# A change to a kernel

A Trainium2 kernel in raw Bass. Each change is traced through the code before it is run; then its result is given, and at the end why.

## The inputs

From the reference program:

~~~python
D_MODEL = 1024
BATCH = 1
SEQ = 1024
DEPTH = 2
GRID_W = 64
CTX_LEN = 256
N_EVEN = (DEPTH + 1) // 2
N_ODD = DEPTH // 2
EPS = 1e-6
CHUNK = 128
A_WIDTH = D_MODEL // 2
A_GROUPS = 4
A_GROUP_W = A_WIDTH // A_GROUPS
B_WIDTH = D_MODEL // 2
B_CH = 16
B_GROUPS = B_WIDTH // B_CH
B_STATE = 64
EVEN_IN = 3 * A_WIDTH + 2 * B_WIDTH
EVEN_MIX = A_WIDTH + B_WIDTH
HEAD_DIM = 128
N_Q = D_MODEL // HEAD_DIM
N_KV = 2
Q_PER_KV = N_Q // N_KV
C_WIDTH = N_Q * HEAD_DIM
KV_WIDTH = N_KV * HEAD_DIM
ODD_IN = 2 * C_WIDTH + 2 * KV_WIDTH
Q_BLOCK = 128
ROPE_THETA = 10000.0
ROPE_PAIRS = HEAD_DIM // 4
kernel_name = "hybrid_gmlp_s5_gqa_prefix_trunk"
~~~

The reference program's inputs, by name, type and shape:

~~~text
x: float32 [1, 1024, 1024]
c: float32 [1, 1024]
ctx: float32 [1, 256, 1024]
c_ctx: float32 [1024]
norm_g: float32 [2, 1024]
w_mod: float32 [2, 1024, 3072]
b_mod: float32 [2, 3072]
we_in: float32 [1, 1024, 2560]
we_out: float32 [1, 1024, 1024]
gm_v_g: float32 [1, 512]
gm_w_s: float32 [1, 4, 128, 128]
gm_b_s: float32 [1, 4, 128]
s5_lam_re: float32 [1, 2, 32, 64]
s5_lam_im: float32 [1, 2, 32, 64]
s5_log_dt: float32 [1, 2, 32]
s5_b_re: float32 [1, 2, 32, 64, 16]
s5_b_im: float32 [1, 2, 32, 64, 16]
s5_c_re: float32 [1, 2, 32, 16, 64]
s5_c_im: float32 [1, 2, 32, 16, 64]
s5_d: float32 [1, 512]
s5_w_glu: float32 [1, 512, 512]
s5_b_glu: float32 [1, 512]
wo_in: float32 [1, 1024, 2560]
wo_out: float32 [1, 1024, 1024]
q_norm_g: float32 [1, 128]
k_norm_g: float32 [1, 128]
final_g: float32 [1024]
~~~

## The kernel

This version passes the check below. Parts that the changes do not touch are left out, as marked.

~~~python
import math
from contextlib import ExitStack
import numpy as np
from concourse import mybir
F32 = mybir.dt.float32
F32R = mybir.dt.float32r
I32 = mybir.dt.int32
ACT = mybir.ActivationFunctionType
ALU = mybir.AluOpType
AX = mybir.AxisListType
P = 128
D = 1024
KT = D // P
NCTX, SEQ = 256, 1024
TOK = NCTX + SEQ
CT, LT = NCTX // P, SEQ // P
TT = CT + LT
EPS = 1e-6
# ... lines 19 to 21 left out
G = 32
HC = 16
NS = 64
# ... lines 25 to 30 left out
SLOT = 4096
NSLOT = 3
QC = 256
# ... lines 34 to 42 stand in the diff
            return es.enter_context(nc.sbuf_tensor(name, [P, n], dt))
        def sem(name):
            return es.enter_context(nc.semaphore(name))
        bop_d = nc.dram_tensor("bop_scratch", (2, P, 2, 16, P), F32, kind="Internal").ap()
        ct_d = nc.dram_tensor("cop_t_scratch", (4, P, 3, 8, P), F32, kind="Internal").ap()
        gate_d = nc.dram_tensor("gate_scratch", (LT, NKV, P, HPK, P), F32, kind="Internal").ap()
        x1_d = nc.dram_tensor("x1_scratch", (SEQ, D), F32, kind="Internal").ap()
        def region(name, n, *layouts):
            got = []
            for i, parts in enumerate(layouts):
# ... lines 53 to 65 left out
        RC, c_lo, Vh, ot_hi_c = region("region_c", 10240, [("c_lo", 0, 10240)], [("v_hi", 0, 2560), ("ot_hi_c", 6144, 3072)])
# ... lines 67 to 70 left out
        shared = sb("shared", 3072)
        ident = sb("ident", P)
        small = sb("small", 336)
        L8 = sb("lam8", P)
        rt = sb("rec_tmp", P)
        ps = es.enter_context(nc.psum_tensor("ps", [P, 8, 512], F32))
# ... lines 77 to 85 left out
        NCOL = 84
        colv = sm(NCOL)
# ... lines 88 to 96 left out
        epsc, onec = sm(1), sm(1)
# ... lines 98 to 114 left out
        Kraw = RB[:, 0:2560].rearrange("p (t f) -> p t f", f=256)
        gst = RB[:, 0:1024].rearrange("p (a n) -> p a n", a=2)
# ... lines 117 to 126 stand in the diff
        Yl = RC[:, 0:4096].rearrange("p (g s c) -> p g s c", s=CH, c=HC)
        Yc = RC[:, 4096:8192].rearrange("p (g s c) -> p g s c", s=CH, c=HC)
        hperm = RC[:, 8192:10240].rearrange("p (k t) -> p k t", t=NCTX)
        mixT = RC[:, :].rearrange("p (k t) -> p k t", t=TOK)
        qTh, qTl = (q.rearrange("p (i h q) -> p i h q", i=2, q=P) for q in (qTh, qTl))
        nm = nm.rearrange("p (i n) -> p i n", i=2)
        PF = [RC[:, a:a + 512] for a in (2560, 9216, 9728)] + [gst[:, 0], gst[:, 1]]
        Vl, Vh = (q.rearrange("p (t f) -> p t f", f=256) for q in (Vl, Vh))
        psum_p = RC[:, 3072:4096].rearrange("p (i n) -> p i n", i=2)
        GR = RC[:, 4096:4608]
        gbuf = RC[:, 5120:6144].rearrange("p (i n) -> p i n", i=2)
        OTh = [(ot_hi_a[:, D * t:D * t + D] if t < 5 else ot_hi_c[:, D * (t - 5):D * (t - 4)]).rearrange("p (h q) -> p h q", q=P)
               for t in range(LT)]
        fjunk = RC[:, 0:1024]
        zt = RA[:, 5120:7168].rearrange("p (a n) -> p a n", a=8)
        braw = RD[:, 0:1024].rearrange("p (r g h) -> p r g h", r=2, h=HC)
        cltmp = RD[:, 0:576].rearrange("p (g k o) -> p g k o", g=4, o=HC)
        BB = RD[:, 1024:2048].rearrange("p (r g h) -> p r g h", r=2, h=HC)
        Cx = RD[:, 2048:3072].rearrange("p (r g h) -> p r g h", r=2, h=HC)
# ... lines 146 to 161 left out
        shc = cutter(shared, 3072)
        lamr, lami, ldt = shc(G), shc(G), shc(G)
        s5t = [shc(G) for _ in range(24)]
        ki, kj = shc(G).bitcast(I32), shc(G).bitcast(I32)
        LP = shc(9 * 64).rearrange("p (k r g) -> p k r g", r=2, g=G)
        LPc = shc(9 * 64).rearrange("p (k r g) -> p k r g", r=2, g=G)
        LPb = shc(8 * 64).rearrange("p (k r g) -> p k r g", r=2, g=G)
        gtb = shared[:, 0:2048].rearrange("p (c f) -> p c f", c=2)
        wsT = shared[:, 2048:2560].rearrange("p (g q) -> p g q", g=4)
        bsb = shared[:, 2560:3072]
        fgb = shared[:, 1024:2048]
        qjunk = shared[:, 2304:2560]
        qss, qms, qrs = (shared[:, 2048 + 84 * i:2132 + 84 * i] for i in range(3))
        s_ld_const, s_ld_par, s_ld_b, s_ld_v, s_ld_ws, s_ld_bs = (
# ... lines 176 to 193 stand in the diff
            sem("vn_ok"), sem("vg_ok"), sem("bl_ok"), sem("bl_tr"), sem("bl_ev"), sem("cl_ok"))
        s_cop_out, s_k_mm, s_k_ev, s_t_in, s_t_out, s_par_dead = (
            sem("cop_out"), sem("k_mm"), sem("k_ev"), sem("t_in"), sem("t_out"), sem("par_dead"))
        s_hperm_ok, s_xs_mm, s_xs_eva, s_xs_evd, s_ws_tr, s_ws_ev = (
            sem("hperm_ok"), sem("xs_mm"), sem("xs_eva"), sem("xs_evd"), sem("ws_tr"), sem("ws_ev"))
        s_u_tr, s_u_ev, s_b_mm, s_b_evf, s_b_evb, s_gt_tr = (
            sem("u_tr"), sem("u_ev"), sem("b_mm"), sem("b_evf"), sem("b_evb"), sem("gt_tr"))
        s_gt_ev, s_rec, s_rec_ok, s_f_mm, s_f_ev, s_ga_ok = (
            sem("gt_ev"), sem("rec"), sem("rec_ok"), sem("f_mm"), sem("f_ev"), sem("ga_ok"))
        s_gm_mm, s_gm_ok, s_hn_f, s_hn_b, s_c_mm, s_c_ev = (
            sem("gm_mm"), sem("gm_ok"), sem("hn_f"), sem("hn_b"), sem("c_mm"), sem("c_ev"))
        s_y1_tr, s_y1_eva, s_y1_evd, s_y2_tr, s_y2_eva, s_y2_evd = (
            sem("y1_tr"), sem("y1_eva"), sem("y1_evd"), sem("y2_tr"), sem("y2_eva"), sem("y2_evd"))
        s_glu_mm, s_glu_sg, s_glu_ok, s_o_mm, s_o_t = (
            sem("glu_mm"), sem("glu_sg"), sem("glu_ok"), sem("o_mm"), sem("o_t"))
        s_o_ok, s_kv_mm, s_kv_ev, s_q_mm, s_q_ev, s_g_mm = (
            sem("o_ok"), sem("kv_mm"), sem("kv_ev"), sem("q_mm"), sem("q_ev"), sem("g_mm"))
        s_g_ev, s_k_ok, s_q_ok, s_kt_tr, s_kt_hi, s_kt_lo = (
            sem("g_ev"), sem("k_ok"), sem("q_ok"), sem("kt_tr"), sem("kt_hi"), sem("kt_lo"))
        s_hd_sq, s_hd_rt, s_ones = (
            sem("hd_sq"), sem("hd_rt"), sem("ones"))
        s_a_qT, s_a_qh, s_a_ql, s_a_mx, s_a_max, s_a_nt, s_a_nm = (
            sem("a_qT"), sem("a_qh"), sem("a_ql"), sem("a_mx"), sem("a_max"), sem("a_nt"), sem("a_nm"))
        s_a_ri, s_a_rt = sem("a_ri"), sem("a_rt")
        s_v_hi, s_v_lo, s_a_ph, s_a_pld, s_a_plp = (
            sem("v_hi"), sem("v_lo"), sem("a_ph"), sem("a_pld"), sem("a_plp"))
        s_a_s, s_a_p, s_a_sum, s_a_sm, s_a_gr, s_a_pv, s_a_o = (
            sem("a_s"), sem("a_p"), sem("a_sum"), sem("a_sm"), sem("a_gr"), sem("a_pv"), sem("a_o"))
        s_z_mm, s_z_t, s_z_ok, s_fin_sq, s_fin_rt, s_fin_g = (
            sem("z_mm"), sem("z_t"), sem("z_ok"), sem("fin_sq"), sem("fin_rt"), sem("fin_g"))
        s_bop_out = [sem(f"bop_out{i}") for i in range(2)]
        ld_x = [sem(f"ld_x{i}") for i in range(5)]
        w_in = [sem(f"w_in{i}") for i in range(NSLOT)]
        M = [("mod0", b) for b in range(6)] + [("mod1", b) for b in range(6)]
# ... lines 228 to 233 left out
        uses = [u for u, _ in early] + late
        slots = [i for _, i in early] + [2 - i % NSLOT for i in range(len(late))]
        place = {u: (slots[i], slots[:i].count(slots[i])) for i, u in enumerate(uses)}
        before = {u: ([None] + [w for w in uses[:i] if place[w][0] == place[u][0]])[-1] for i, u in enumerate(uses)}
        done_when = {M[m]: (s_mod_tr, m + 1) for m in range(12)}
        done_when |= {("v", 0): (s_v_mm, TT), ("xs", 0): (s_xs_mm, CH + 2), ("u", 0): (s_f_mm, 12), ("ga", 0): (s_f_mm, 24),
                      ("gb", 0): (s_f_mm, 36), ("glu", 0): (s_glu_mm, 12)}
        done_when |= {("bop", b): (s_b_mm, 16 * (b + 1)) for b in range(2)}
# ... lines 242 to 245 left out
        source = {"v": (we_in, W), "xs": (we_in, 3 * W), "u": (we_in, 0), "ga": (we_in, 2 * W), "gb": (we_in, 4 * W),
                  "mod0": (w_mod[0:1], 0), "mod1": (w_mod[1:2], 0), "out0": (we_out, 0), "out1": (wo_out, 0),
                  "kv": (wo_in, D), "q": (wo_in, 0), "gate": (wo_in, D + 512)}
# ... lines 249 to 253 left out
        def slot_raw(u):
            return slot(u)[:, 0:SLOT // 2].rearrange("p (k n) -> p k n", n=QC)
# ... lines 256 to 265 stand in the diff
            return (s_a_plp, n) if m % TT in on_pool else (s_a_pld, m + 1 - n)
        block = es.enter_context(nc.Block())
        @block.sync
        def _(sp):
            def ring_load(kind, b):
                u = (kind, b)
                if before[u]:
                    sp.wait_ge(*done_when[before[u]])
                dst = slot(u)
                if kind == "bop":
                    if b == 0:
                        sp.wait_ge(s_bop_out[0], 16 * 8)
                        sp.wait_ge(s_bop_out[1], 16 * 8)
                    src = bop_d[b].rearrange("p r g m -> p (r g m)")
                elif kind == "ct":
                    if b == 0:
                        sp.wait_ge(s_cop_out, 16 * 16)
                        sp.wait_ge(s_t_out, 16 * 4)
                    dst, src = dst[:, 0:3072], ct_d[b].rearrange("p r g m -> p (r g m)")
                elif kind == "glu":
                    dst = dst[:, 0:2048].rearrange("p (k n) -> p k n", n=512)
                    src = s5_w_glu[0].rearrange("(k p) n -> p k n", p=P)
                elif u in splits:
                    wt, a = source[kind]
                    dst = slot_raw(u)
                    src = wt[0][:, a + QC * b:a + QC * b + QC].rearrange("(k p) n -> p k n", p=P)
                else:
                    wt, a = source[kind]
                    dst = dst.rearrange("p (k n) -> p k n", n=512)
                    src = wt[0][:, a + 512 * b:a + 512 * b + 512].rearrange("(k p) n -> p k n", p=P)
                sp.dma_start(dst, src).then_inc(w_in[place[u][0]], 16)
            def token_loads(dst, name):
                sp.dma_start(dst[:, 0:CT, :], ctx_in[0].rearrange("(t p) f -> p t f", p=P)).then_inc(name[0], 16)
# ... lines 299 to 313 stand in the diff
            sp.wait_ge(s_h_tr, 24)
            sp.dma_start(dskip[0:HC].rearrange("p g h -> p (g h)"), s5_d.broadcast_to([HC, W])).then_inc(s_ld_ws, 16)
            sp.dma_start(wsraw, gm_w_s[0].rearrange("g p q -> p g q")).then_inc(s_ld_ws, 16)
            def cop_out(half):
                sp.wait_ge(s_cl_ok, half + 1)
                for q in range(2):
                    for r in range(2):
                        for d in range(2):
                            rows, k0 = slice(d * NS, (d + 1) * NS), 1 - d
                            sp.dma_start(ct_d[2 * half + q, rows, r].rearrange("p g (s o) -> p g s o", o=HC),
                                         CL[rows, r, 8 * q:8 * q + 8, k0:k0 + CH, :]).then_inc(s_cop_out, 16)
            def t_in(half):
                sp.wait_ge(s_k_ev, 4 * (half + 1))
                gs = slice(16 * half, 16 * half + 16)
                for s in range(CH):
                    rows = slice(HC * s, HC * s + HC)
                    sp.dma_start(Tsb[rows, gs, HC * s:P].rearrange("p g (k o) -> p g k o", o=HC),
                                 Kt[0:HC, :, 0:CH - s, :]).then_inc(s_t_in, 16)
                    if s:
                        sp.dma_start(Tsb[rows, gs, 0:HC * s].rearrange("p g (k o) -> p g k o", o=HC),
                                     Kt[32:32 + HC, :, 7 - s:7, :]).then_inc(s_t_in, 16)
            def t_out(half):
                sp.wait_ge(s_t_in, 16 * 15 * (half + 1))
                for q in range(2):
# ... lines 338 to 359 stand in the diff
            sp.dma_start(bsb, gm_b_s[0].rearrange("g (o q) -> o (g q)", o=1).broadcast_to([P, 512])).then_inc(s_ld_bs, 16)
            for u in uses[uses.index(("u", 0)):uses.index(("out0", 1)) + 1]:
                ring_load(*u)
            sp.wait_ge(s_y2_tr, 12)
            token_loads(x1, ld_x)
            ring_load("out0", 2)
# ... lines 366 to 368 left out
            sp.dma_start(L8[:], q_norm_g.broadcast_to([P, HD])).then_inc(s_ld_gain, 16)
            sp.dma_start(rt[:], k_norm_g.broadcast_to([P, HD])).then_inc(s_ld_gain, 16)
            ring_load("out0", 3)
            ring_load("kv", 0)
            ring_load("kv", 1)
# ... lines 374 to 379 left out
            for j in range(2 * NH):
                h, half = divmod(j, 2)
                sp.wait_ge(s_g_ev, j + 1)
                sp.dma_start(gate_d[4 * half:4 * half + 4, h // HPK, :, h % HPK, :].rearrange("b p q -> p b q"),
                             gst[:, half].rearrange("p (b q) -> p b q", q=P)).then_inc(s_gate_out[half], 16)
                if j % 4 == 3:
                    ring_load(*uses[uses.index(("gate", 3)) + j // 4])
            for half in range(2):
                sp.wait_ge(s_gate_out[half], 16 * NH)
            for i in range(2 * LT):
# ... lines 390 to 392 left out
                if i == 0:
                    sp.wait_ge(s_q_ok, 4 * LT)
                    sp.wait_ge(s_gt_ev, 6)
                    sp.dma_start(fgb, final_g.rearrange("(o f) -> o f", o=1).broadcast_to([P, D])).then_inc(s_ld_fin, 16)
# ... lines 397 to 406 left out
        def _(pool):
            g = nc.gpsimd
            n = [0]
            def step(ins):
                n[0] += 1
                ins.then_inc(s_pchain, 1)
                pool.wait_ge(s_pchain, n[0])
            pool.wait_ge(s_rs0, 1)
            for t in range(1, TT, 2):
                g.tensor_scalar(X[:, t], X[:, t], rstd[:, t:t + 1], None, ALU.mult).then_inc(s_xnp, 1)
            pool.wait_ge(s_par_ok, 1)
# ... lines 418 to 501 left out
        @block.scalar
        def _(act):
# ... lines 504 to 521 stand in the diff
                a.activation(junk, Xt, ACT.Square, accum_out=ssq[:, t:t + 1]).then_inc(done, 1)
            def weights_round(u):
                act.wait_ge(w_in[place[u][0]], 16 * (place[u][1] + 1))
                copy(slot_parts(u)[0], slot_raw(u)).then_inc(s_w_hi, 1)
            def mod_row(m):
                act.wait_ge(s_mod_mm, m + 1)
                copy(slot(M[m])[0:2, 0:512], ps[0:2, 6, :]).then_inc(s_mod_row, 1)
            def bop_evac(j):
# ... lines 530 to 532 left out
                copy(bstage[:, j % 2], ps[:, j % 4, :]).then_inc(s_bl_ev, 1)
            def between_tiles(work):
                for kind, i in work:
                    if kind == "rows":
                        mod_row(i)
# ... lines 538 to 544 stand in the diff
                squares(X[:, t], RB[:, 0:D], t, s_sq)
# ... lines 546 to 551 stand in the diff
            for t in range(0, TT, 2):
                a.activation(X[:, t], X[:, t], ACT.Copy, scale=rstd[:, t:t + 1]).then_inc(s_xna, 1)
            for q, (t0, nt) in enumerate(CHUNKS):
                for k in range(KT):
                    j = KT * q + k
                    act.wait_ge(s_h_tr, j + 1)
                    copy(hT0[:, k, t0:t0 + nt], ps[:, j % 4, 0:nt]).then_inc(s_h_ev, 1)
                if q < 2:
                    mod_row(q + 2)
            act.wait_ge(s_mod_ok, 1)
            act.wait_ge(s_h_ev, 24)
            for q, (t0, nt) in enumerate(CHUNKS):
# ... lines 564 to 567 left out
            for t in range(TT):
                act.wait_ge(s_v_mm, t + 1)
                copy(vt[:, t], ps[:, 4 + t % 2, :]).then_inc(s_v_ev, 1)
                between_tiles(after_v.get(t, ()))
            act.wait_ge(s_h_evd, 12)
            act.wait_ge(s_bop_out[0], 16 * 8)
            act.wait_ge(s_bop_out[1], 16 * 8)
            copy(hperm.rearrange("p k (s n) -> p k s n", s=CH),
                 hT0[:, :, 0:NCTX].rearrange("p k (n s) -> p k s n", s=CH)).then_inc(s_hperm_ok, 1)
# ... lines 577 to 586 stand in the diff
                m = min(3, G - 3 * j)
                act.wait_ge(s_u_tr, j + 1)
                copy(U[:, 3 * j:3 * j + m, :].rearrange("p g n -> p (g n)"), ps[:, j % 4, 0:m * NCH]).then_inc(s_u_ev, 1)
# ... lines 590 to 592 left out
            for j in range(32):
                q, r = divmod(j, 2)
                act.wait_ge(s_b_mm, j + 1)
                copy(H[0:NS, 1:NCH + 1, r, 2 * q:2 * q + 2].rearrange("p n g -> p g n"),
                     ps[0:NS, j % 4, 0:2 * NCH].rearrange("p (g n) -> p g n", n=NCH)).then_inc(s_b_evf, 1)
# ... lines 598 to 601 left out
            for part in range(3):
                for fb in range(FB):
                    for q, (t0, nt) in enumerate(CHUNKS):
# ... lines 605 to 611 left out
            for r in range(2):
                mod_row(10 + r)
                copy(Hn[0:NS, r], H[0:NS, 0:NCH, r, :].rearrange("p n g -> p g n")).then_inc(s_hn_f, 1)
# ... lines 615 to 652 left out
            def x1_norms(q, tiles):
                act.wait_ge(s_rs0, q + 1)
                for t in tiles:
                    if t == 3:
                        act.wait_ge(s_x1[0], 16)
                    a.activation(xn[t], x1[:, t], ACT.Copy, scale=rstd[:, t:t + 1]).then_inc(s_xna, 1)
            for q, (t0, nt) in enumerate(CHUNKS):
# ... lines 660 to 663 left out
                cols = slice(t0 // P, (t0 + nt) // P)
                a.activation(rstd[:, cols], ssq[:, cols], ACT.Sqrt, bias=epsc, scale=1.0 / D).then_inc(s_rt1, 1)
# ... lines 666 to 676 left out
            def head_root(c0, n, seen):
                act.wait_ge(s_hd_sq, seen)
                a.activation(qrs[:, c0:c0 + n], qss[:, c0:c0 + n], ACT.Sqrt, bias=epsc, scale=1.0 / HD).then_inc(s_hd_rt, 1)
# ... lines 680 to 727 left out
            for m in range(TT * 2 * LT):
# ... lines 729 to 734 left out
                if m == 3:
                    for half in range(2):
                        act.wait_ge(s_gate_out[half], 16 * NH)
# ... lines 738 to 749 left out
            for t in range(LT):
# ... lines 751 to 753 left out
                a.activation(rstd[:, t:t + 1], ssq[:, t:t + 1], ACT.Sqrt, bias=epsc, scale=1.0 / D).then_inc(s_fin_rt, 1)
        @block.vector
        def _(dve):
            v = nc.vector
            n = [0]
            def step(ins):
                n[0] += 1
                ins.then_inc(s_chain, 1)
                dve.wait_ge(s_chain, n[0])
            def tt(o, a, b, op):
                step(v.tensor_tensor(o, a, b, op))
            def ts(o, a, s1, op1, s2=None, op2=ALU.bypass):
                step(v.tensor_scalar(o, a, s1, s2, op1, op2))
            def cp(o, a):
                step(v.tensor_copy(o, a))
            def refined(ss, m, rr):
                step(v.reciprocal(rr, rr))
                tt(ss, rr, rr, ALU.mult)
                tt(ss, ss, m, ALU.mult)
                ts(ss, ss, -0.5, ALU.mult, 1.5, ALU.add)
                tt(rr, rr, ss, ALU.mult)
# ... lines 775 to 791 stand in the diff
                ts(t4, xin, -87.0, ALU.max, 88.0, ALU.min)
                ts(ki, t4, 1.0 / math.log(2.0), ALU.mult)
                cp(kf, ki)
# ... lines 795 to 803 left out
                cp(ki, kf)
# ... lines 805 to 807 left out
            exp_(dt, ldt)
            tt(xe, lamr, dt, ALU.mult)
            exp_(mg, xe)
            tt(th, lami, dt, ALU.mult)
            ts(ki, th, 2.0 / math.pi, ALU.mult)
            cp(kf, ki)
            cp(rr, th)
# ... lines 815 to 818 left out
            ts(s_, r2, 1.0 / 362880, ALU.mult, -1.0 / 5040, ALU.add)
            for q in (1.0 / 120, -1.0 / 6, 1.0):
# ... lines 821 to 826 stand in the diff
                ts(c_, c_, q, ALU.add)
            ts(kj, ki, 1, ALU.bitwise_and)
            cp(odd, kj)
# ... lines 830 to 836 left out
            for o, add in ((sn, 0.0), (cn, 1.0)):
                ts(kf, kf, add, ALU.add)
                cp(ki, kf)
                ts(kj, ki, 1, ALU.logical_shift_right, 1, ALU.bitwise_and)
                cp(sg, kj)
                ts(sg, sg, -2.0, ALU.mult, 1.0, ALU.add)
# ... lines 843 to 851 stand in the diff
            step(v.reciprocal(den, den))
            ts(t3, lr, -1.0, ALU.add)
            tt(t1, t3, lamr, ALU.mult)
            tt(t2, li, lami, ALU.mult)
            tt(t1, t1, t2, ALU.add)
            tt(fr, t1, den, ALU.mult)
            tt(t1, li, lamr, ALU.mult)
            tt(t2, t3, lami, ALU.mult)
            tt(t1, t1, t2, ALU.subtract)
            tt(fi, t1, den, ALU.mult)
            step(v.memset(LP[:, 0, 0], 1.0))
            step(v.memset(LP[:, 0, 1], 0.0))
            cp(LP[:, 1, 0], lr)
            cp(LP[:, 1, 1], li)
            for m in (1, 2, 4):
                A = [LP[:, 1:m + 1, r] for r in range(2)]
                M = [LP[:, m, r].unsqueeze(1).broadcast_to([P, m, G]) for r in range(2)]
                O = [LP[:, m + 1:2 * m + 1, r] for r in range(2)]
                tmp = ctmp[:, 0:m * G].rearrange("p (m g) -> p m g", g=G)
                tt(O[0], A[0], M[0], ALU.mult)
                tt(tmp, A[1], M[1], ALU.mult)
                tt(O[0], O[0], tmp, ALU.subtract)
                tt(O[1], A[0], M[1], ALU.mult)
                tt(tmp, A[1], M[0], ALU.mult)
                tt(O[1], O[1], tmp, ALU.add)
            fwd, bwd = slice(0, NS), slice(NS, P)
            cp(LPc[fwd], LP[fwd])
            cp(LPc[bwd], LP[bwd, ::-1])
            cp(LPb[fwd], LP[fwd, 7::-1])
            cp(LPb[bwd], LP[bwd, 0:8])
            cp(L8[:, 0:32], LP[:, 8, 0])
# ... lines 883 to 889 stand in the diff
            tt(tmp, braw[:, 1], F[1], ALU.mult)
            tt(BB[:, 0], BB[:, 0], tmp, ALU.subtract)
# ... lines 892 to 901 stand in the diff
                v.tensor_tensor(modc[l][:, b0:b1], ps[:, 7, 64 * l + 2 * b0:64 * l + 2 * b1].rearrange("p (b c) -> p b c", c=2),
                                bmod[l][:, b0:b1].unsqueeze(2).broadcast_to([P, b1 - b0, 2]), ALU.add).then_inc(s_mod_ev, 1)
                dve.wait_ge(s_mod_ev, {4: 1, 6: 2, 10: 3, 12: 4}[k])
            def make_a(l):
                ts(hA[l], modc[l][:, 8:16], 1.0, ALU.add)
                v.tensor_tensor(hA[l], hA[l], ng[l].unsqueeze(2).broadcast_to([P, KT, 2]), ALU.mult).then_inc(s_mod_ok, 1)
                dve.wait_ge(s_mod_ok, l + 1)
            mod_evac(0, 4, 0, 16)
            make_a(0)
            dve.wait_ge(s_h_ev, 24)
            for q, (t0, nt) in enumerate(CHUNKS):
# ... lines 913 to 916 left out
            def build_cl(half):
                if half:
# ... lines 919 to 933 left out
                dve.wait_ge(s_cl_ok, half + 1)
            def k_evac(half):
                dve.wait_ge(s_ld_ws, 16 * 2)
                if half:
                    dve.wait_ge(s_t_in, 16 * 15)
                for q in range(4):
                    dve.wait_ge(s_k_mm, 4 * half + q + 1)
                    g4 = slice(4 * q, 4 * q + 4)
                    a4 = slice(16 * half + 4 * q, 16 * half + 4 * q + 4)
                    bk = ps[:, q, :].rearrange("p (g k o) -> p g k o", k=CH, o=HC)
                    cp(Kt[32:32 + HC, g4, 0:7], bk[32:32 + HC, :, 0:7])
                    cp(Kt[0:HC, g4], bk[0:HC])
                    tt(ddtmp[0:HC], ident[0:HC, 0:HC].unsqueeze(1).broadcast_to([HC, 4, HC]), dskip[0:HC, a4, :], ALU.mult)
                    v.tensor_tensor(Kt[0:HC, g4, 0], Kt[0:HC, g4, 0], ddtmp[0:HC], ALU.add).then_inc(s_k_ev, 1)
                    dve.wait_ge(s_k_ev, 4 * half + q + 1)
# ... lines 949 to 966 stand in the diff
                for q in range(4):
                    v.tensor_copy(Yc[0:CCH, :, 4 * j + q, :],
                                  ps[32 * q:32 * q + 32, 4 + j, :].rearrange("p (g c) -> p g c", c=HC)).then_inc(s_xs_evd, 1)
            mod_evac(1, 10, 0, 16)
# ... lines 971 to 1007 left out
            for r in range(2):
                v.tensor_copy(Hn[NS:P, r, :, 0:CCH], H[NS:P, CCH - 1::-1, r, :].rearrange("p n g -> p g n")).then_inc(s_hn_b, 1)
                v.tensor_copy(Hn[NS:P, r, :, CCH:NCH], H[NS:P, NCH - 1:CCH - 1:-1, r, :].rearrange("p n g -> p g n")).then_inc(s_hn_b, 1)
# ... lines 1011 to 1038 left out
            def x1_rstd(c):
                row_rstd(c)
                v.tensor_copy(small[:, 299:300], small[:, 0:1]).then_inc(s_rs0, 1)
# ... lines 1042 to 1095 left out
            def head_rstd(b, c0, n):
                cols = slice(c0, c0 + n)
# ... lines 1098 to 1108 left out
            for j in range(4 * LT):
# ... lines 1110 to 1117 left out
                if j == LT - 1:
                    for k in range(6):
# ... lines 1120 to 1122 left out
                        cols = slice(512 * q_, 512 * q_ + nt)
# ... lines 1124 to 1185 left out
            for j in range(4 * LT + 1):
# ... lines 1187 to 1192 left out
                if j > 3 * LT:
                    t = j - 3 * LT - 1
                    dve.wait_ge(s_fin_rt, t + 1)
                    row_rstd(slice(t, t + 1))
# ... lines 1197 to 1199 left out
        def _(pe):
# ... lines 1201 to 1203 left out
                pe.wait_ge(w_in[place[u][0]], 16 * (place[u][1] + 1))
                return u
# ... lines 1206 to 1222 stand in the diff
                    pe.wait_ge(s_mod_row, m)
                for k in range(KT):
                    last = te.matmul(ps[0:2, 6, :], cond[:, k], slot_kn(u)[:, k], start=k == 0, stop=k == KT - 1)
                last.then_inc(s_mod_mm, 1)
            def mod_cols(m):
                l, b = divmod(m, 6)
                pe.wait_ge(s_mod_row, m + 1)
                if m in (4, 6, 10):
                    pe.wait_ge(s_mod_ev, {4: 1, 6: 2, 10: 3}[m])
                for f in range(4):
                    o = 64 * l + 2 * (4 * b + f)
# ... lines 1234 to 1240 stand in the diff
                    j = KT * q + k
                    if j >= 4:
                        readers(j - 4)
                    for t in range(nt // P):
                        if k == 0:
                            pe.wait_ge(*x_ok(t0 // P + t))
                        last = tr(ps[:, j % 4, t * P:t * P + P], Xr[t0 // P + t][:, P * k:P * k + P])
                    last.then_inc(tr_done, 1)
            def h0_readers(j):
                pe.wait_ge(s_h_ev, j + 1)
            def x0_ok(t):
                return (s_xnp, (t + 1) // 2) if t % 2 else (s_xna, t // 2 + 1)
            def x1_ok(t):
                if t >= 3 and t % 2:
                    return s_xna, TT // 2 + (t - 1) // 2
# ... lines 1256 to 1266 left out
            pe.wait_ge(s_h_ev, 24)
            def token_major(u, bank, lhs, signal):
                for k in range(KT):
                    last = te.matmul(ps[:, bank, :], lhs(k), slot_kn(u)[:, k], start=k == 0, stop=k == KT - 1)
# ... lines 1271 to 1279 stand in the diff
                        base = P * m
                        for r in range(2):
                            te.matmul(ps[0:HC, q, base:base + HC], BB[:, r, g], Cx[:, r, g], start=r == 0, stop=r == 1)
                        for d in range(2):
                            rows, o = slice(d * NS, (d + 1) * NS), base + (HC if d == 0 else 0)
                            for r in range(2):
                                last = te.matmul(ps[32 * d:32 * d + HC, q, o:o + 7 * HC], BB[rows, r, g],
                                                 CL[rows, r, gl, 1:8].rearrange("p k o -> p (k o)"), start=r == 0, stop=r == 1)
                    last.then_inc(s_k_mm, 1)
            def bop_transposes(j):
                q, r = divmod(j, 2)
# ... lines 1291 to 1298 stand in the diff
            def between_tiles(work):
                for kind, i in work:
                    if kind == "rows":
                        mod_rows(i)
                    if kind == "cols":
                        mod_cols(i)
                    if kind == "lags":
                        lags(i)
# ... lines 1307 to 1313 stand in the diff
                    pe.wait_ge(s_h_eva, {0: 4, 2: 8, 6: 12}[t])
                    pe.wait_ge(s_h_evd, {0: 4, 2: 8, 6: 12}[t])
# ... lines 1316 to 1318 left out
                between_tiles(after_v.get(t, ()))
            u = arrived("xs", 0)
            pe.wait_ge(s_v_ev, TT)
            for s in range(CH):
                if s >= 2:
                    pe.wait_ge(s_xs_eva, s - 1)
                token_major(u, 4 + s % 2, lambda k: hT0[:, k, NCTX + s:TOK:CH], s_xs_mm)
                between_tiles(after_xs.get(s, ()))
            pe.wait_ge(s_hperm_ok, 1)
# ... lines 1328 to 1333 stand in the diff
                last = tr(ps[:, 5, P * g:P * g + P], wsraw[:, g])
            last.then_inc(s_ws_tr, 1)
            pe.wait_ge(s_k_ev, 8)
            for j in range(11):
                if j >= 4:
                    pe.wait_ge(s_u_ev, j - 3)
                for m in range(min(3, G - 3 * j)):
                    g = 3 * j + m
                    tr(ps[:, j % 4, NCH * m:NCH * m + CCH], Yc[0:CCH, g].rearrange("p s c -> p (s c)"))
                    last = tr(ps[:, j % 4, NCH * m + CCH:NCH * (m + 1)], Yl[:, g].rearrange("p s c -> p (s c)"))
                last.then_inc(s_u_tr, 1)
            pe.wait_ge(s_u_ev, 11)
            for j in range(32):
                q, r = divmod(j, 2)
                u = arrived("bop", q // 8)
# ... lines 1349 to 1363 left out
            pe.wait_ge(s_mod_ev, 3)
# ... lines 1365 to 1396 left out
            pe.wait_ge(s_mod_ev, 4)
# ... lines 1398 to 1409 left out
            pe.wait_ge(s_mod_ok, 2)
# ... lines 1411 to 1529 left out
            def max_rows(i):
                pe.wait_ge(s_a_max, HPK * (i + 1))
                tr(ps[0:HPK, 2, 256:256 + P], smax[:, i % 2]).then_inc(s_a_nt, 1)
# ... lines 1533 to 1572 left out
            for j in range(2 * NH):
                h, half = divmod(j, 2)
# ... lines 1575 to 1578 left out
                fs, cols = slice(P * (h % 2), P * (h % 2) + P), slice(NCTX + 512 * half, NCTX + 512 * half + 512)
# ... lines 1580 to 1623 left out
_ROPE = (np.arange(SEQ)[:, None] // 64, np.arange(SEQ)[:, None] % 64)
def kernel(**inputs):
# ... lines 1626 to 1629 left out
    def declare(name, a):
        arrays[name] = a
        args.append(nc.dram_tensor(name, a.shape, mybir.dt.from_np(a.dtype), kind="ExternalInput").ap())
# ... lines 1633 to 1640 stand in the diff
    declare("rope_cos", np.cos(ang).astype(np.float32))
    declare("rope_sin", np.sin(ang).astype(np.float32))
    out = nc.dram_tensor("out", (1, SEQ, D), F32, kind="ExternalOutput").ap()
    build(nc, *args, out)
    r = run_bass_kernel_spmd(nc, [arrays], core_ids=[0])
    return r.results[0]["out"]
~~~

## The check

Each version is built for the chip and then run in the instruction-level simulator with its race detector on. The run must end, and the outputs must be finite and agree with the reference within bounds. A version can fail by a data race, a semaphore race, a deadlock, NaN or inf, wrong values, a read of memory that it has not written, or a refusal by the build. The simulator fills memory that was never written with NaN and refuses most reads of bytes that still belong to an earlier tile.

## Change 1, to the kernel above

~~~diff
--- before.py
+++ after.py
@@ -34,9 +34,8 @@
 CHUNKS = [(0, 256), (256, 512), (768, 512)]
 LN2_HI, LN2_LO = 0.693359375, -2.12194440e-4
 PIO2 = (1.5703125, 4.83751296997e-4, 7.54978995489e-8)
-def build(nc, x, c, ctx_in, c_ctx, norm_g, w_mod, b_mod, we_in, we_out, gm_v_g, gm_w_s, gm_b_s,
-          s5_lam_re, s5_lam_im, s5_log_dt, s5_b_re, s5_b_im, s5_c_re, s5_c_im, s5_d,
-          s5_w_glu, s5_b_glu, wo_in, wo_out, q_norm_g, k_norm_g, final_g,
+def build(nc, x, ctx_in, cols_in, w_mod, we_in, we_out, gm_v_g, gm_w_s, gm_b_s,
+          lam_in, s5_log_dt, b_in, c_in, s5_d, s5_w_glu, wo_in, wo_out, q_norm_g, k_norm_g, final_g,
           ident_in, cos_in, sin_in, out):
     with ExitStack() as es:
         def sb(name, n, dt=F32):
@@ -117,10 +116,6 @@
         ones = RB[:, 1024:1152]
         Vt = RB[:, 2560:5120].rearrange("p (t f) -> p t f", f=256)
         KTh, KTl = (q.rearrange("p (j t) -> p j t", t=TOK) for q in (KTh, KTl))
-        lraw = RC[:, 0:384].rearrange("p (a m) -> p a m", a=3)
-        ldraw = RC[:, 384:386]
-        colrow = RC[:, 1536:1664]
-        craw = RC[:, 512:1536].rearrange("p (r q m) -> p r q m", r=2, m=P)
         BL = RC[:, 0:8192].rearrange("p (r g s h) -> p r g s h", r=2, g=G, h=HC)
         btmp = RC[:, 8192:9216].rearrange("p (g s h) -> p g s h", g=8, h=HC)
         bstage = RC[:, 9216:10240].rearrange("p (a m) -> p a m", a=2)
@@ -176,18 +171,18 @@
             sem("ld_const"), sem("ld_par"), sem("ld_b"), sem("ld_v"), sem("ld_ws"), sem("ld_bs"))
         s_ld_tab, s_ld_gain, s_ld_fin, s_stored, s_w_hi, s_w_lo = (
             sem("ld_tab"), sem("ld_gain"), sem("ld_fin"), sem("stored"), sem("w_hi"), sem("w_lo"))
-        s_mod_row, s_mod_tr, s_lam_ok, s_mod_ev, s_rt0, s_rs0, s_xna, s_xnp, s_h_ev = (
-            sem("mod_row"), sem("mod_tr"), sem("lam_ok"), sem("mod_ev"), sem("rt0"), sem("rs0"), sem("xna"), sem("xnp"), sem("h_ev"))
+        s_mod_row, s_mod_tr, s_mod_ev, s_rt0, s_rs0, s_xna, s_xnp, s_h_ev = (
+            sem("mod_row"), sem("mod_tr"), sem("mod_ev"), sem("rt0"), sem("rs0"), sem("xna"), sem("xnp"), sem("h_ev"))
         s_x1 = [sem(f"x1_{i}") for i in range(4)]
         s_gate_out, s_gate_in = ([sem(f"{n}{i}") for i in range(2)] for n in ("gate_out", "gate_in"))
         s_mix_hi, s_mix_lo, s_sq1, s_rt1, s_xn1, s_h1_tr = (
             sem("mix_hi"), sem("mix_lo"), sem("sq1"), sem("rt1"), sem("xn1"), sem("h1_tr"))
         s_h1_hi, s_h1_t, s_h1_lo, s_a_oh, s_a_ol = (
             sem("h1_hi"), sem("h1_t"), sem("h1_lo"), sem("a_oh"), sem("a_ol"))
-        s_chain, s_pchain, s_lraw_ok, s_par_tr, s_par_ok, s_cond_ok = (
-            sem("chain"), sem("pchain"), sem("lraw_ok"), sem("par_tr"), sem("par_ok"), sem("cond_ok"))
-        s_col_ok, s_mod_mm, s_mod_ok, s_sq, s_rt_req, s_rt_ok = (
-            sem("col_ok"), sem("mod_mm"), sem("mod_ok"), sem("sq"), sem("rt_req"), sem("rt_ok"))
+        s_chain, s_pchain, s_ld_cols, s_consts, s_par_ok, s_cond_ok = (
+            sem("chain"), sem("pchain"), sem("ld_cols"), sem("consts"), sem("par_ok"), sem("cond_ok"))
+        s_mod_mm, s_mod_ok, s_sq, s_rt_req, s_rt_ok = (
+            sem("mod_mm"), sem("mod_ok"), sem("sq"), sem("rt_req"), sem("rt_ok"))
         s_h_tr, s_h_eva, s_h_evd, s_v_mm, s_v_ev = (
             sem("h_tr"), sem("h_eva"), sem("h_evd"), sem("v_mm"), sem("v_ev"))
         s_vn_ok, s_vg_ok, s_bl_ok, s_bl_tr, s_bl_ev, s_cl_ok = (
@@ -256,10 +251,10 @@
         def slot_parts(u):
             i = place[u][0]
             return [q.rearrange("p (k n) -> p k n", n=QC) for q in (w_split[2 * i + 1], w_split[2 * i])]
-        after_v = {2: [("lags", 0)], 4: [("bop", 0)], 5: [("bop", 4)], 6: [("bop", 8)],
-                   7: [("bop", 12), ("rows", 4)], 8: [("cols", 4), ("lags", 1)]}
-        after_xs = {0: [("rows", 5)], 1: [("cols", 5), ("rows", 6)], 2: [("cols", 6)], 3: [("rows", 7)],
-                    4: [("cols", 7), ("rows", 8)], 5: [("cols", 8)], 6: [("rows", 9)], 7: [("cols", 9)]}
+        after_v = {3: [("rows", 4)], 4: [("cols", 4), ("bop", 0)], 5: [("bop", 4)], 6: [("bop", 8)], 7: [("lags", 0)],
+                   8: [("rows", 5)], 9: [("cols", 5), ("bop", 12)]}
+        after_xs = {3: [("rows", 6)], 5: [("cols", 6)], 6: [("rows", 7)], 7: [("cols", 7), ("lags", 1)]}
+        after_ctx = [("rows", 8), ("cols", 8), ("rows", 9), ("cols", 9)]
         on_pool = (1, 3, 5)
         def p_rest_done(m):
             n = len(on_pool) * (m // TT) + sum(t <= m % TT for t in on_pool)
@@ -299,15 +294,11 @@
                 for t in range(0, LT, 2):
                     sp.dma_start(dst[:, CT + t:CT + t + 2, :],
                                  x[0, t * P:(t + 2) * P, :].rearrange("(t p) f -> p t f", p=P)).then_inc(name[1 + t // 2], 16)
-            sp.dma_start(ident[:], ident_in).then_inc(s_ld_const, 16)
-            r0 = 0
-            for rows in (c[0], c_ctx, b_mod[0], b_mod[1], norm_g[0], norm_g[1], s5_b_glu[0]):
-                rows = rows.rearrange("(k p) -> k p", p=P)
-                sp.dma_start(colrow[r0:r0 + rows.shape[0]], rows).then_inc(s_ld_const, 16)
-                r0 += rows.shape[0]
+            sp.dma_start(colv, cols_in).then_inc(s_ld_cols, 16)
             ring_load(*M[0])
             token_loads(X, ld_x)
-            for u in uses[1:6]:
+            sp.dma_start(ident[:], ident_in).then_inc(s_ld_const, 16)
+            for u in uses[1:7]:
                 ring_load(*u)
             sp.wait_ge(s_par_ok, 1)
             sp.dma_start(vgb, gm_v_g.broadcast_to([P, W])).then_inc(s_ld_v, 16)
@@ -338,22 +329,21 @@
                     a = 16 * half + 8 * q
                     sp.dma_start(ct_d[2 * half + q, :, 2], Tsb[:, a:a + 8, :]).then_inc(s_t_out, 16)
             cop_out(0)
-            t_in(0)
-            t_out(0)
-            ring_load(*M[4])
+            ring_load(*M[5])
             for j in range(16):
                 q, r = divmod(j, 2)
                 sp.wait_ge(s_bl_ev, j + 1)
                 sp.dma_start(bop_d[q // 4, :, r, 4 * (q % 4):4 * (q % 4) + 4, :],
                              bstage[:, j % 2].rearrange("p (g m) -> p g m", m=P)).then_inc(s_bop_out[j % 2], 16)
+            t_in(0)
+            ring_load(*M[6])
+            t_out(0)
+            ring_load(*M[7])
             cop_out(1)
-            ring_load(*M[5])
+            ring_load(*M[8])
+            ring_load(*M[9])
             t_in(1)
             t_out(1)
-            ring_load(*M[6])
-            ring_load(*M[7])
-            ring_load(*M[8])
-            ring_load(*M[9])
             ring_load("bop", 0)
             ring_load("bop", 1)
             sp.wait_ge(s_par_dead, 1)
@@ -504,18 +494,11 @@
             a = nc.scalar
             def copy(o, i):
                 return a.activation(o, i, ACT.Copy)
-            for k, tensor in enumerate((s5_lam_re, s5_lam_im)):
-                act.dma_start(lraw[0:G, k].rearrange("g (d p) -> g d p", d=2),
-                              tensor[0].rearrange("d g p -> g d p")).then_inc(s_ld_par, 16)
-            act.dma_start(ldraw[0:G], s5_log_dt[0].rearrange("d g -> g d"), allow_slow_non_contiguous=True).then_inc(s_ld_par, 16)
-            for r, tensor in enumerate((s5_c_re, s5_c_im)):
-                for d in range(2):
-                    act.dma_start(craw[:, r, :, d * NS:(d + 1) * NS],
-                                  tensor[0, d].rearrange("(q g) h p -> (g h) q p", q=4)).then_inc(s_ld_par, 16)
-            for r, tensor in enumerate((s5_b_re, s5_b_im)):
-                for d in range(2):
-                    act.dma_start(braw[d * NS:(d + 1) * NS, r],
-                                  tensor[0, d].rearrange("g p h -> p g h")).then_inc(s_ld_b, 16)
+            act.dma_start(shared[:, 0:2 * G], lam_in).then_inc(s_ld_par, 16)
+            for d in range(2):
+                act.dma_start(ldt[d * NS:(d + 1) * NS], s5_log_dt[0, d:d + 1].broadcast_to([NS, G])).then_inc(s_ld_par, 16)
+            act.dma_start(braw.rearrange("p r g h -> p (r g h)"), b_in).then_inc(s_ld_b, 16)
+            act.dma_start(Cx.rearrange("p r g h -> p (r g h)"), c_in).then_inc(s_ld_b, 16)
             def squares(Xt, junk, t, done):
                 if t:
                     act.wait_ge(done, t)
@@ -538,7 +521,7 @@
                     if kind == "bop":
                         for j in range(i, i + 4):
                             bop_evac(j)
-            act.wait_ge(s_col_ok, 1)
+            act.wait_ge(s_ld_cols, 16)
             a.activation(cond, cond, ACT.Silu).then_inc(s_cond_ok, 1)
             for t in range(TT):
                 act.wait_ge(ld_x[t // 2], 16)
@@ -546,6 +529,7 @@
                 if t == 5:
                     mod_row(0)
             act.wait_ge(s_sq, TT)
+            act.wait_ge(s_consts, 2)
             a.activation(rstd, ssq, ACT.Sqrt, bias=epsc, scale=1.0 / D).then_inc(s_rt0, 1)
             mod_row(1)
             act.wait_ge(s_rs0, 1)
@@ -577,10 +561,11 @@
             for s in range(CH):
                 act.wait_ge(s_xs_mm, s + 1)
                 copy(Yl[:, :, s, :], ps[:, 4 + s % 2, :].rearrange("p (g c) -> p g c", c=HC)).then_inc(s_xs_eva, 1)
-                if s == 5:
+                if s == 7:
                     act.wait_ge(s_rt_req, 1)
                     a.activation(rstd, msq, ACT.Sqrt).then_inc(s_rt_ok, 1)
                 between_tiles(after_xs.get(s, ()))
+            between_tiles(after_ctx)
             act.wait_ge(s_t_out, 16 * 4)
             act.wait_ge(s_ws_ev, 1)
             for j in range(11):
@@ -775,17 +760,9 @@
             def row_rstd(c):
                 ts(msq[:, c], ssq[:, c], 1.0 / D, ALU.mult, EPS, ALU.add)
                 refined(ssq[:, c], msq[:, c], rstd[:, c])
-            step(v.memset(epsc, EPS))
-            step(v.memset(onec, 1.0))
-            dve.wait_ge(s_par_tr, 1)
-            v.tensor_copy(colv, ps[:, 6, 0:NCOL]).then_inc(s_col_ok, 1)
-            dve.wait_ge(s_ld_par, 16 * 7)
-            v.tensor_copy(lraw[0:G, 2].rearrange("g (d p) -> g d p", d=2),
-                          ldraw[0:G].unsqueeze(2).broadcast_to([G, 2, NS])).then_inc(s_lraw_ok, 1)
-            dve.wait_ge(s_par_tr, 2)
-            for k, dst in enumerate((lamr, lami, ldt)):
-                v.tensor_copy(dst, ps[:, 7, 32 * k:32 * k + 32]).then_inc(s_lam_ok, 1)
-            dve.wait_ge(s_lam_ok, 3)
+            v.memset(epsc, EPS).then_inc(s_consts, 1)
+            v.memset(onec, 1.0).then_inc(s_consts, 1)
+            dve.wait_ge(s_ld_par, 16 * 3)
             (dt, xe, kf, rr, ex, mg, s_, c_, r2, odd, sg, sn, cn, lr, li, fr, fi, t1, t2, t3, den, msk, t4, th) = s5t
             def exp_(o, xin):
                 ts(msk, xin, -87.0, ALU.is_ge)
@@ -821,6 +798,9 @@
                 tt(s_, s_, r2, ALU.mult)
                 ts(s_, s_, q, ALU.add)
             tt(s_, s_, rr, ALU.mult)
+            dve.wait_ge(s_rt0, 1)
+            row_rstd(slice(0, TT))
+            v.tensor_copy(small[:, 335:336], small[:, 0:1]).then_inc(s_rs0, 1)
             ts(c_, r2, -1.0 / 3628800, ALU.mult, 1.0 / 40320, ALU.add)
             for q in (-1.0 / 720, 1.0 / 24, -0.5, 1.0):
                 tt(c_, c_, r2, ALU.mult)
@@ -843,9 +823,6 @@
                 tt(o, o, sg, ALU.mult)
             tt(lr, mg, cn, ALU.mult)
             tt(li, mg, sn, ALU.mult)
-            dve.wait_ge(s_rt0, 1)
-            row_rstd(slice(0, TT))
-            v.tensor_copy(small[:, 335:336], small[:, 0:1]).then_inc(s_rs0, 1)
             tt(den, lamr, lamr, ALU.mult)
             tt(t1, lami, lami, ALU.mult)
             tt(den, den, t1, ALU.add)
@@ -883,7 +860,7 @@
             cp(L8[:, 32:64], LP[:, 8, 0])
             cp(L8[:, 64:96], LP[:, 8, 1])
             ts(L8[:, 96:128], LP[:, 8, 1], -1.0, ALU.mult)
-            dve.wait_ge(s_ld_b, 16 * 4)
+            dve.wait_ge(s_ld_b, 16 * 2)
             F = [q.unsqueeze(2).broadcast_to([P, G, HC]) for q in (fr, fi)]
             tmp = ctmp.rearrange("p (g h) -> p g h", h=HC)
             tt(BB[:, 0], braw[:, 0], F[0], ALU.mult)
@@ -892,10 +869,7 @@
             tt(BB[:, 1], braw[:, 1], F[0], ALU.mult)
             tt(tmp, braw[:, 0], F[1], ALU.mult)
             tt(BB[:, 1], BB[:, 1], tmp, ALU.add)
-            dve.wait_ge(s_par_tr, 4)
-            cp(Cx[:, 0], ps[:, 4, :].rearrange("p (g h) -> p g h", h=HC))
-            v.tensor_scalar(Cx[:, 1], ps[:, 5, :].rearrange("p (g h) -> p g h", h=HC), -1.0, None,
-                            ALU.mult).then_inc(s_par_ok, 1)
+            v.tensor_scalar(Cx[:, 1], Cx[:, 1], -1.0, None, ALU.mult).then_inc(s_par_ok, 1)
             dve.wait_ge(s_par_ok, 1)
             def mod_evac(l, k, b0, b1):
                 dve.wait_ge(s_mod_tr, k)
@@ -949,18 +923,18 @@
             build_cl(0)
             k_evac(0)
             build_cl(1)
-            k_evac(1)
+            mod_evac(0, 6, 16, 24)
             for t in range(TT):
                 dve.wait_ge(s_v_ev, t + 1)
                 step(v.bn_stats(bnst, vt[:, t]))
                 step(v.bn_aggr(mv[:, t], bnst))
-            mod_evac(0, 6, 16, 24)
             ts(msq.unsqueeze(2), mv[:, :, 1:2], EPS, ALU.add)
             v.tensor_copy(ssq, msq).then_inc(s_rt_req, 1)
             dve.wait_ge(s_rt_ok, 1)
             refined(ssq, msq, rstd)
             for t in range(TT):
                 v.tensor_scalar(vt[:, t], vt[:, t], mv[:, t, 0:1], rstd[:, t:t + 1], ALU.subtract, ALU.mult).then_inc(s_vn_ok, 1)
+            k_evac(1)
             dve.wait_ge(s_bl_tr, 16)
             for j in range(2):
                 dve.wait_ge(s_xs_mm, CH + j + 1)
@@ -1206,17 +1180,7 @@
             def tr(o, i):
                 m = i.shape[0]
                 return te.transpose(o, i, ident[0:m, 0:m])
-            pe.wait_ge(s_ld_const, 16 * 8)
-            tr(ps[:, 6, 0:NCOL], colrow[0:NCOL]).then_inc(s_par_tr, 1)
-            pe.wait_ge(s_ld_par, 16 * 7)
-            pe.wait_ge(s_lraw_ok, 1)
-            for k in range(3):
-                last = tr(ps[:, 7, 32 * k:32 * k + 32], lraw[0:G, k])
-            last.then_inc(s_par_tr, 1)
-            for r in range(2):
-                for q in range(4):
-                    last = tr(ps[:, 4 + r, P * q:P * q + P], craw[:, r, q])
-                last.then_inc(s_par_tr, 1)
+            pe.wait_ge(s_ld_const, 16)
             def mod_rows(m):
                 u = arrived(*M[m])
                 if m:
@@ -1234,7 +1198,6 @@
                     last = tr(ps[:, 7, o:o + 2], slot(M[m])[0:2, P * f:P * f + P])
                 last.then_inc(s_mod_tr, 1)
             pe.wait_ge(s_cond_ok, 1)
-            pe.wait_ge(s_lam_ok, 3)
             def to_features(q, Xr, x_ok, tr_done, readers):
                 t0, nt = CHUNKS[q]
                 for k in range(KT):
@@ -1271,9 +1234,9 @@
                 last.then_inc(signal, 1)
             def lags(half):
                 pe.wait_ge(s_cl_ok, half + 1)
+                pe.wait_ge(s_bl_ev, 16 if half else 12)
                 if half:
                     pe.wait_ge(s_k_ev, 4)
-                    pe.wait_ge(s_bl_ev, 16)
                 for q in range(4):
                     for m in range(4):
                         gl, g = 4 * q + m, 16 * half + 4 * q + m
@@ -1291,8 +1254,8 @@
                 pe.wait_ge(s_bl_ok, q // 2 + 1)
                 if j >= 4:
                     pe.wait_ge(s_bl_ev, j - 3)
-                else:
-                    pe.wait_ge(s_k_ev, j + 1)
+                if j >= 12:
+                    pe.wait_ge(s_k_ev, j - 11)
                 for m in range(4):
                     last = tr(ps[:, j % 4, P * m:P * m + P], BL[:, r, 4 * q + m].rearrange("p s h -> p (s h)"))
                 last.then_inc(s_bl_tr, 1)
@@ -1307,7 +1270,6 @@
                     if kind == "bop":
                         for j in range(i, i + 4):
                             bop_transposes(j)
-            pe.wait_ge(s_par_ok, 1)
             u = arrived("v", 0)
             for t in range(TT):
                 if t in (0, 2, 6):
@@ -1328,6 +1290,7 @@
             for j in range(2):
                 pe.wait_ge(s_xs_eva, 7 + j)
                 token_major(u, 4 + j, lambda k: hperm[:, k, P * j:P * j + P], s_xs_mm)
+            between_tiles(after_ctx)
             pe.wait_ge(s_xs_evd, 8)
             pe.wait_ge(s_ld_ws, 32)
             for g in range(4):
@@ -1633,8 +1596,15 @@
     names = ["x", "c", "ctx", "c_ctx", "norm_g", "w_mod", "b_mod", "we_in", "we_out", "gm_v_g", "gm_w_s", "gm_b_s",
              "s5_lam_re", "s5_lam_im", "s5_log_dt", "s5_b_re", "s5_b_im", "s5_c_re", "s5_c_im", "s5_d",
              "s5_w_glu", "s5_b_glu", "wo_in", "wo_out", "q_norm_g", "k_norm_g", "final_g"]
-    for name in names:
-        declare(f"in_{name}", np.ascontiguousarray(inputs[name]))
+    laid = {name: inputs[name] for name in names}
+    rows = [inputs[name].reshape(-1, P) for name in ("c", "c_ctx", "b_mod", "norm_g", "s5_b_glu")]
+    laid["cols"] = np.concatenate(rows).T
+    laid["lam"] = np.stack([inputs[name][0].transpose(0, 2, 1).reshape(P, G) for name in ("s5_lam_re", "s5_lam_im")], 1).reshape(P, 2 * G)
+    laid["s5_b"] = np.stack([inputs[name][0].transpose(0, 2, 1, 3).reshape(P, G * HC) for name in ("s5_b_re", "s5_b_im")], 1).reshape(P, -1)
+    laid["s5_c"] = np.stack([inputs[name][0].transpose(0, 3, 1, 2).reshape(P, G * HC) for name in ("s5_c_re", "s5_c_im")], 1).reshape(P, -1)
+    for name in ("x", "ctx", "cols", "w_mod", "we_in", "we_out", "gm_v_g", "gm_w_s", "gm_b_s", "lam", "s5_log_dt", "s5_b", "s5_c",
+                 "s5_d", "s5_w_glu", "wo_in", "wo_out", "q_norm_g", "k_norm_g", "final_g"):
+        declare(f"in_{name}", np.ascontiguousarray(laid[name]))
     freqs = 10000.0 ** (-np.arange(HD // 4, dtype=np.float32) / np.float32(HD // 4))
     ang = np.concatenate([(p.astype(np.float32) * freqs).astype(np.float32) for p in _ROPE], axis=1)
     declare("identity", np.eye(P, dtype=np.float32))
~~~

### Trace

1. The diff in order, touched objects only.
 - Signature: `cols_in`, `lam_in`, `b_in`, `c_in` replace raw parameters.
 - Views `lraw`, `ldraw`, `colrow`, `craw` in RC go.
 - Semaphores: `s_lam_ok`, `s_lraw_ok`, `s_par_tr`, `s_col_ok` go; `s_ld_cols`, `s_consts` come.
 - `after_v`, `after_xs` change; `after_ctx` is new.
 - SP: `colv` load, `ident` load, `uses[1:7]`, and a new order of M5 to M9, bop stores, `t_in`, `t_out`.
 - ACT: parameter DMAs into `shared`, `ldt`, `braw`, `Cx`; new waits; the root moves from s == 5 to s == 7.
 - DVE: the constants now increment `s_consts`; the first `row_rstd`, `mod_evac(0, 6, 16, 24)` and `k_evac(1)` move; parameter copies go.
 - PE: parameter transposes go; waits in `lags` and `bop_transposes` change.
 - Host: four packed arrays.

2. Host layouts. `cols`: c 8 rows, c_ctx 8, b_mod 2*24, norm_g 2*8, s5_b_glu 4, so 84 = `NCOL`, in the old row order; the transpose gives [128, 84]. The count 24 per layer agrees with six 512-wide `w_mod` blocks. `lam`: (2, 32, 64) transposed to (2, 64, 32) and reshaped to (128, 32), so partition d*64+p. Stacking on axis 1 puts re at 0:32 and im at 32:64, which are the first two cuts of `shc`, `lamr` and `lami`.

3. `s5_b`: (d, g, p, h) becomes (d, p, g, h), as the old "g p h -> p g h" did. `s5_c`: (d, g, h, p) with transpose(0, 3, 1, 2) becomes (d, p, g, h), what the old PE transposes left in `Cx`. `Cx[:, 1]` is then negated in place. The declare order matches the signature name by name. `ldt` receives `s5_log_dt[0, d:d+1]` over 64 partitions for each d, so all 128 are written.

4. Parameter waits. `s_ld_par`: one load plus two makes 48, and DVE waits `16 * 3` before `exp_(dt, ldt)`. `s_ld_b`: two loads make 32, and `16 * 2` stands before the first `braw` read and thus before the `Cx` negation. Each wait takes the full sum; the Trainium skill's DMA page warns that with two DMAs in flight on one semaphore a smaller count can pass before a DMA has fully landed. Does an early `Cx` load overwrite something live in RD[2048:3072]? The printed views put `braw`, `BB` and `Cx` apart; the place of `ctmp` is in left-out lines, so nothing is concluded against it.

5. `colv`: ACT waits `s_ld_cols` 16 before Silu. Later readers `bmod` and `ng` come behind `s_mod_tr` 4, which follows PE, which followed `s_cond_ok`, so the load is ordered before them. PE waits `s_ld_const` 16 before the first transpose; DVE reads `ident` only after `s_k_mm`.

6. Constants. Both memsets increment `s_consts`; ACT waits 2 before using `epsc`. The earlier `row_rstd` uses `ssq`, `msq`, `rstd`, and none of `s_`, `rr`, `r2`. Its wait `s_rt0` needs ACT squares and `mod_row(0)`, which need SP loads and `cond_ok`, and nothing from DVE but the memsets already issued. No cycle.

7. Removed PE wait `s_par_ok`. Who orders `BB` and `Cx` for `lags(0)`? DVE passes `s_par_ok` before `build_cl(0)`, and `lags` waits `s_cl_ok` 1, so both are complete. The banks 4 and 5 formerly read by DVE as parameters are no longer used that way.

8. PSUM banks 0 to 3. `bop_transposes(0..3)` write banks 0..3 after `pe.wait_ge(s_h_ev, 24)`, so the feature evacuations are finished. j = 4..11 wait `s_bl_ev` j-3. `lags(0)` after v tile 7 waits `s_bl_ev` 12, so j = 8..11 are evacuated. j = 12..15 wait `s_k_ev` 1..4, bank by bank, matching `k_evac(0)` on q = 0..3. `lags(1)` waits `s_bl_ev` 16 and `s_k_ev` 4. No bank is open to two engines here.

9. ACT and SP around bop. ACT evacuates 0..3 after tile 4, 8..11 after tile 6, 12..15 after tile 9. SP stores each as `s_bl_ev` rises and has already passed `cop_out(0)`. Could `lags(0)` need `t_in(0)`, now behind all 16 stores? `k_evac(0)` has no `s_t_in` wait, so `s_k_ev` 4 arrives, j = 12..15 run, the stores end, and `t_in(0)` goes.

10. M4 is now in `uses[1:7]`; its rows run after tile 3. M5 is loaded after `cop_out(0)`, with rows after tile 8. Is M5's slot that of v? Then SP would wait `s_v_mm` 10 while PE at tile 8 waits for M5, a deadlock. The `early` list with its slots is left out. The old positions, M5 rows at xs 0 and M6 rows at xs 1, fit M5 following either M4 or v. The printed code does not settle it. If M5 follows M4, the load waits `s_mod_tr` 5, reached at tile 4, and closes.

11. M6 to M9. M6 follows `t_in(0)`, rows at xs 3; by then v is finished. M7 follows `t_out(0)`, rows at xs 6. M8 follows `cop_out(1)`, which needs `s_cl_ok` 2; DVE does `build_cl(1)` straight after `k_evac(0)`. M8 and M9 rows are in `after_ctx`, behind `cols` 6 and 7 and both context products, so any earlier occupant is released. M9 before `t_in(1)` holds nothing that PE needs for rows 9.

12. DVE order. `mod_evac(0, 6, 16, 24)` waits `s_mod_tr` 6: cols 5 run after tile 9 and need only ACT's `mod_row(5)` after its tile 8. PE's cols 6 wait `s_mod_ev` 2, so bank 7 is read before being rewritten. Then statistics give `s_rt_req`; ACT waits for it at s == 7, after `s_xs_eva` 8 has been issued, and PE is not needed by DVE at that point. `refined` follows `s_rt_ok`.

13. `k_evac(1)` waits `s_t_in` 240 from `t_in(0)` and `s_k_mm` 5..8 from `lags(1)` at xs 7. PE then does the context tiles, rows and cols 8 and 9, and waits `s_xs_evd` 8, which DVE reaches after `k_evac(1)`. Cols 9 make `s_mod_tr` 10 before that wait. `mod_evac(1, 10, 0, 16)` is met. SP's `t_in(1)` waits `s_k_ev` 8, available. No circle.

14. RC reuse. `hperm` at 8192:10240 waits for both `s_bop_out` at 128. `Yl` writes begin after that, and `Yc` waits `s_bl_tr` 16, so BL is dead in both cases.

15. Weighed: the packed layouts, bank handovers and the reordered DVE and SP queues close. The riskiest new bank use is `lags(0)` on banks just holding bop transposes, closed by `pe.wait_ge(s_bl_ev, 16 if half else 12)`. The one residual is M5's slot, and with it a possible deadlock that no printed line proves. The forecast is a pass.

Verdict before the run: it passes the check (chance of passing: 73 in 100).

### Result

The version passed the check. It also gave the right result on a Trainium2 chip.

## Why change 1 passed

A near version failed with a data race:

~~~text
RaceCondition: Single-core race (core 0)
READ(small) without proper synchronization with prior op WRITE(small) which is DVE instruction #1, but this READ is only synchronized with DVE instructions through #0.
Prior Instruction I-3445 : DVE Memset out=[dt.float32@small_set+254:[[336, 128], [1, 1]]] mode=Const constant=897988541  update:S[chain]++1
Current Instruction I-1324 : ACT Activation wait:S[sq]>=10 out=[dt.float32@small_set+232:[[336, 128], [1, 10]]] in=[dt.float32@small_set+212:[[336, 128], [1, 10]], dt.float32@small_set+254:[[336, 128], [1, 1]], 0.0009765625, 0] func=ActivationFunctionType.Sqrt  update:S[rt0]++1
~~~

From that version to this one (the hunks that bear on the fault; 6 others are left out):

~~~diff
--- before.py
+++ after.py
@@ -180,6 +180,6 @@
         s_h1_hi, s_h1_t, s_h1_lo, s_a_oh, s_a_ol = (
             sem("h1_hi"), sem("h1_t"), sem("h1_lo"), sem("a_oh"), sem("a_ol"))
-        s_chain, s_pchain, s_ld_cols, s_par_ok, s_cond_ok = (
-            sem("chain"), sem("pchain"), sem("ld_cols"), sem("par_ok"), sem("cond_ok"))
+        s_chain, s_pchain, s_ld_cols, s_consts, s_par_ok, s_cond_ok = (
+            sem("chain"), sem("pchain"), sem("ld_cols"), sem("consts"), sem("par_ok"), sem("cond_ok"))
         s_mod_mm, s_mod_ok, s_sq, s_rt_req, s_rt_ok = (
             sem("mod_mm"), sem("mod_ok"), sem("sq"), sem("rt_req"), sem("rt_ok"))
@@ -531,4 +530,5 @@
                     mod_row(0)
             act.wait_ge(s_sq, TT)
+            act.wait_ge(s_consts, 2)
             a.activation(rstd, ssq, ACT.Sqrt, bias=epsc, scale=1.0 / D).then_inc(s_rt0, 1)
             mod_row(1)
@@ -761,6 +761,6 @@
                 ts(msq[:, c], ssq[:, c], 1.0 / D, ALU.mult, EPS, ALU.add)
                 refined(ssq[:, c], msq[:, c], rstd[:, c])
-            step(v.memset(epsc, EPS))
-            step(v.memset(onec, 1.0))
+            v.memset(epsc, EPS).then_inc(s_consts, 1)
+            v.memset(onec, 1.0).then_inc(s_consts, 1)
             dve.wait_ge(s_ld_par, 16 * 3)
             (dt, xe, kf, rr, ex, mg, s_, c_, r2, odd, sg, sn, cn, lr, li, fr, fi, t1, t2, t3, den, msk, t4, th) = s5t
~~~

The easiest break is the ordering that left with `s_col_ok`. In the kernel before the change, DVE chained both memsets with `step`, and only then incremented `s_col_ok`. ACT waited for that before Silu, so its later root, which reads `epsc`, was ordered behind the memset by a wait that named only the columns. The change loads `colv` by DMA, and ACT now waits `s_ld_cols` 16, which says nothing about DVE.

The near version shows the loss. Its root waits `S[sq]>=10` and reads `small_set+254`. The message pairs that read with a DVE Memset updating `S[chain]`, whose constant 897988541 is the bit pattern of 1e-6, so it is `step(v.memset(epsc, EPS))`. No wait on ACT's path covered it.

Here each memset increments `s_consts`, and `act.wait_ge(s_consts, 2)` stands directly before the root. Two increments are all that exist, so 2 means both constants have landed. The DVE memsets wait for nothing, so the wait cannot close a cycle. The rule comes from the message: a read needs synchronization with the prior write, and the engines' separate streams, stated by the Trainium skill's overview, supply none.

The other moved handovers carry their own waits, such as `pe.wait_ge(s_bl_ev, 16 if half else 12)` and `pe.wait_ge(s_k_ev, j - 11)`. Removing those alone is not run.

The trace in hindsight. The forecast was right. Step 6 decided it: "ACT waits 2 before using `epsc`". It did not name the removed `s_col_ok` wait that had carried this order, and step 15 named `lags(0)` as the riskiest new bank use and M5's slot as the one residual, without listing this order among the risks.



Step 10 rested on the left-out `early` list, and step 4 left the place of `ctmp` open. The pass settles both: M5 does not block the queue behind v, and the early `Cx` load races with nothing the detector saw. `build_cl` and the guard in `bop_evac` also have left-out lines, so steps 9, 11 and 13 lean partly on them.

To carry over. When a change moves a load from an engine's copy to a DMA and replaces the wait, list every earlier write on that engine that the old wait also covered, constants set by memset included. Check that for each later cross-engine reader of them some wait still covers the write.
